# A change to a kernel

A Trainium2 kernel in Tile for eight cores. Each change is traced through the code before it is run; then its result is given, and at the end why.

## The inputs

From the reference program:

~~~python
D_MODEL = 1024
BATCH = 1
SEQ = 1024
DEPTH = 1
CHUNK = 64
D_MIX = D_MODEL
D_HGRN = D_MIX // 2
D_CONV = D_MIX - D_HGRN
HGRN_HEAD_DIM = 128
HGRN_HEADS = D_HGRN // HGRN_HEAD_DIM
CONV_WIDTH = 3
CONV_GROUPS = 8
EPS = 1e-6
IN_COLS = 4 * D_HGRN + 4 * D_CONV
kernel_name = "hgrn2_shortconv_parallel_hybrid"
_drawn_inputs = setup_float32
def setup_float32(seed: int = 0) -> dict:
    key = jax.random.key(0)
    ks = jax.random.split(key, 9)
    f32 = jnp.float32
    x = jax.random.normal(ks[0], (BATCH, SEQ, D_MODEL), f32)
    norm_gain = 1.0 + 0.02 * jax.random.normal(ks[1], (DEPTH, D_MODEL), f32)
    w_in = jax.random.normal(ks[2], (DEPTH, D_MODEL, IN_COLS), f32) * D_MODEL ** -0.5
    lb_logits = 1.0 + 0.1 * jax.random.normal(ks[3], (DEPTH + 1, D_HGRN), f32)
    conv_w = jax.random.normal(ks[4], (DEPTH, CONV_WIDTH, D_CONV), f32) * CONV_WIDTH ** -0.5
    hgrn_norm_gain = 1.0 + 0.02 * jax.random.normal(ks[5], (DEPTH, D_HGRN), f32)
    conv_norm_gain = 1.0 + 0.02 * jax.random.normal(ks[6], (DEPTH, D_CONV), f32)
    w_out = jax.random.normal(ks[7], (DEPTH, D_MIX, D_MODEL), f32) * D_MIX ** -0.5
    final_norm_gain = 1.0 + 0.02 * jax.random.normal(ks[8], (D_MODEL,), f32)
    return {"x": x, "norm_gain": norm_gain, "w_in": w_in, "lb_logits": lb_logits,
            "conv_w": conv_w, "hgrn_norm_gain": hgrn_norm_gain,
            "conv_norm_gain": conv_norm_gain, "w_out": w_out,
            "final_norm_gain": final_norm_gain}
def setup_float32(seed=0):
    import zlib
    import numpy as np
    out = dict(_drawn_inputs(seed))
    spreads = {}
    factors = {}
    for name, (base, spread) in spreads.items():
        noise = np.random.default_rng([zlib.crc32(name.encode()), seed]).standard_normal(out[name].shape)
        drawn = base * np.exp(spread * noise) if base else spread * noise
        out[name] = __import__('jax').numpy.asarray(drawn.astype(out[name].dtype))
    for name, factor in factors.items():
        out[name] = (out[name] * factor).astype(out[name].dtype)
    return out
def setup_inputs():
    return {k: jnp.asarray(v).astype(jnp.bfloat16) for k, v in setup_float32(0).items()}
~~~

## The kernel

This version passes the check below.

~~~python
import ml_dtypes
import numpy as np
import concourse.bass as bass
import concourse.tile as tile
from concourse import mybir
from concourse.kernels.custom_comms.operand import DstId, remote_transfer
from concourse.libnrt import (
    TRN2_NUM_CORES_PER_NODE,
    PhysicalAddress,
    get_dma_mask_from_physical,
    logical_to_physical_core_id,
)
NODE = TRN2_NUM_CORES_PER_NODE
FP = mybir.dt.float32
BF = mybir.dt.bfloat16
ACT = mybir.ActivationFunctionType
ALU = mybir.AluOpType
P = 128
T = 512
EPS = 1e-6
def input_shard_spec():
    heads = ("core_b", "hbm")
    return {
        "x": (None, "core_a", None),
        "lb_logits": (None, heads),
        "conv_w": (None, None, heads),
        "hgrn_norm_gain": (None, heads),
        "conv_norm_gain": (None, heads),
    }
def _peer(node, lg, rank):
    src = logical_to_physical_core_id(lg, node, trn_type="TRN2")
    dst = logical_to_physical_core_id(lg - lg % 8 + rank, node, trn_type="TRN2")
    pa = PhysicalAddress.from_phys(dst)
    return DstId(rid=pa.rid, pnc=pa.pnc), get_dma_mask_from_physical(src, dst)
def _pick(mask, taken, n):
    free = [e for e in range(16) if (mask & ~taken) >> e & 1][:n]
    assert len(free) == n
    return sum(1 << e for e in free)
def kernel(tc: tile.TileContext, ins: dict, outs: list) -> None:
    nc = tc.nc
    x = ins["x"][0]
    w_in = ins["w_in"][0]
    w_out = ins["w_out"][0]
    out = outs[0][0]
    eye = np.eye(P, dtype=np.float32)
    s = np.arange(P)
    tri = (s[:, None] % 64 <= s[None, :64]).astype(np.float32)
    blk = (s[:, None] // 64 == s[None, :] // 64).astype(np.float32) / 64.0
    ctab = nc.inline_tensor(np.concatenate([eye, tri, blk], axis=1).astype(ml_dtypes.bfloat16), name="ctab")
    with (
        tc.sbuf_pool(name="sb", bufs=1) as sb,
        tc.psum_pool(name="ps", bufs=8) as ps,
    ):
        def bank(shape, dt=FP, name="bank"):
            return ps.tile(shape, dt, name=name, tag="bank")
        E = mybir.EngineType
        ms = tc.manual_schedule(engines={E.Activation, E.PE, E.DVE, E.Pool})
        ms.__enter__()
        nc.scalar.preload_act_table_set("silu_and_others")
        xt = []
        h_t = nc.tensor.partition_id() % 4
        for m in range(4):
            xm = sb.tile([P, 1024], BF, name=f"x{m}")
            nc.sync.dma_start(out=xm[:], in_=x[m * P : (m + 1) * P, :])
            xt.append(xm)
        rows = sb.tile([16, P], BF, name="rows")
        cst = sb.tile([P, 320], BF, name="cst")
        warm = sb.tile([P, T], BF, name="warm")
        nc.vector.memset(rows[:], 0.0)
        nc.vector.memset(warm[:], 0.0)
        nc.scalar.dma_start(out=cst[:], in_=ctab[:, :])
        nc.scalar.dma_start(out=rows[0:8, :], in_=ins["norm_gain"][0].rearrange("(r c) -> r c", c=P))
        nc.scalar.dma_start(out=rows[10:12, :], in_=ins["lb_logits"][:, :])
        nc.gpsimd.dma_start(out=rows[8:9, :], in_=ins["hgrn_norm_gain"][:, :])
        nc.gpsimd.dma_start(out=rows[9:10, :], in_=ins["conv_norm_gain"][:, :])
        nc.gpsimd.dma_start(out=rows[12:15, :], in_=ins["conv_w"][0])
        ident = cst[:, 0:128]
        tri2 = cst[:, 128:192]
        blkones = cst[:, 192:320]
        pid = nc.sync.partition_id()
        h_s = pid % 4
        col = dict(q=0, f=1, i=2, za=3, u=4, b=5, c=6, zb=7)
        order = ["f", "i", "q", "u", "c", "b", "za", "zb"]
        w_v = w_in.rearrange("(k p) c -> p k c", p=P)
        W = {}
        for g in order:
            wg = sb.tile([P, 8, P], BF, name=f"w_{g}")
            nc.sync.dma_start(out=wg[:], in_=w_v[:, :, bass.ds(h_s * P + col[g] * 512, P)])
            W[g] = wg
        wo = sb.tile([P, 8, 1024], BF, name="wo")
        def load_wo(ab):
            for sl in range(4):
                row = ((h_g + sl) % 4) * P + ab * 512
                nc.gpsimd.dma_start(out=wo[:, 4 * ab + sl, :], in_=w_out[bass.ds(row, P), :])
        xr = sb.tile([P, 1024], BF, name="xr")
        nc.sync.dma_start(out=xr[:], in_=x[bass.ds(h_s * P, P), :])
        fg = sb.tile([P, 1024], BF, name="fg")
        nc.sync.dma_start(out=fg[:], in_=ins["final_norm_gain"][None, :].to_broadcast([P, 1024]))
        hh = sb.tile([P, 8, 2], BF, name="hh")
        s_in = sb.tile([P, P], BF, name="s_in")
        mix_in = [sb.tile([P, 3, P], BF, name=f"mix_in{i}") for i in range(2)]
        rb = sb.tile([P, 8, 1024], BF, name="rb")
        coll = tc.collective(
            replica_groups=[list(range(8))],
            shared_outs=[hh[:], s_in[:], mix_in[0][:], mix_in[1][:], rb[:]],
            sems=12,
        )
        cc = coll.__enter__()
        sem_x, sem_s = cc.sems[:2]
        sem_m = cc.sems[2:4]
        sem_o = [None] + list(cc.sems[4:11])
        sem_h = cc.sems[11]
        def arms():
            for arm in tc.SwitchCoreId([mybir.EngineType.Pool], n=4 * NODE):
                yield arm.node_id_4 & 1, arm.logical, arm.logical % 8
        zero = sb.tile([P, P], BF, name="zero")
        nc.gpsimd.memset(zero[:], 0.0)
        ones = sb.tile([P, P], BF, name="ones")
        nc.vector.memset(ones[:], 1.0 / P)
        unit = sb.tile([P, P], BF, name="unit")
        nc.vector.memset(unit[:], 1.0)
        nhalf = sb.tile([P, 1], FP, name="nhalf")
        nc.gpsimd.memset(nhalf[:], -0.5)
        epst = sb.tile([P, 1], FP, name="epst")
        nc.vector.memset(epst[:], EPS)
        reset = sb.tile([P, 2, P], BF, name="reset")
        nc.vector.memset(reset[:], 1.0)
        nc.vector.memset(reset[:, :, 0:1], 0.0)
        sc = sb.tile([P, 4, P], BF, name="sc")
        nc.vector.memset(sc[:], 0.0)
        par = sb.tile([P, 16], FP, name="par")
        lbd = sb.tile([P, 4], FP, name="lbd")
        nfb = sb.tile([P, 1], FP, name="nfb")
        gain_a, gain_b = par[:, 8:9], par[:, 9:10]
        fa, fb = lbd[:, 2:3], lbd[:, 3:4]
        cw = par[:, 12:15]
        hT = sb.tile([P, 8, T], BF, name="hT")
        ss = sb.tile([P, 8], FP, name="ss")
        rs = sb.tile([P, 4], FP, name="rs")
        diag = [sb.tile([P, P], BF, name=f"diag{m}") for m in range(4)]
        junk = [sb.tile([P, 1024], BF, name=f"junk{m}") for m in range(4)]
        hx = sb.tile([P, 8, 2], BF, name="hx")
        wb = bank([P, T])
        def spin(n):
            for _ in range(n):
                nc.tensor.matmul(wb[:], warm[:, 0:P], warm[:], start=True, stop=True)
        spin(3)
        CUT = 640
        def stat_act(m):
            nc.scalar.activation(junk[m][:, 0:CUT], xt[m][:, 0:CUT], ACT.Square, scale=1.0 / 32, accum_out=ss[:, m : m + 1])
        def stat_dve(m):
            nc.vector.scalar_tensor_tensor(
                junk[m][:, CUT:], xt[m][:, CUT:], 1.0 / 1024, xt[m][:, CUT:], ALU.mult, ALU.mult, accum_out=ss[:, m + 4 : m + 5])
        def stat_end(m):
            c = ss[:, m : m + 1]
            nc.vector.tensor_scalar(c, c, ss[:, m + 4 : m + 5], EPS, ALU.add, ALU.add)
            nc.gpsimd.tensor_tensor(rs[:, m : m + 1], c, nhalf[:], ALU.pow)
        def mkdiag(m):
            nc.vector.tensor_scalar(diag[m][:], ident, rs[:, m : m + 1], None, ALU.mult)
        pp = bank([P, 16], BF)
        def trans(tp, m):
            for k in range(8):
                nc.tensor.matmul(
                    tp[k // 2][:, k % 2, (m % 2) * P : (m % 2 + 1) * P], xt[m][:, k * P : (k + 1) * P], ident, start=True, stop=True)
        def evac_dve(pair, tp, j):
            sl = slice(pair * 256, (pair + 1) * 256)
            nc.vector.tensor_tensor(
                hT[:, 2 * j : 2 * j + 2, sl], tp[j][:], par[:, 2 * j : 2 * j + 2].unsqueeze(2).to_broadcast([P, 2, 256]), ALU.mult)
        def evac_act(pair, tp, j):
            sl = slice(pair * 256, (pair + 1) * 256)
            for i in range(2):
                k = 2 * j + i
                nc.scalar.activation(hT[:, k, sl], tp[j][:, i, :], ACT.Copy, scale=par[:, k : k + 1])
        th = sb.tile([P, T], FP, name="th")
        lf = sb.tile([P, T], FP, name="lf")
        kk = sb.tile([P, T], FP, name="kk")
        b = sb.tile([P, 4, P], FP, name="b")
        be = sb.tile([P, 4, P], FP, name="be")
        enb = sb.tile([P, T], FP, name="enb")
        eb = sb.tile([P, 4, P], FP, name="eb")
        kinv = sb.tile([P, T], BF, name="kinv")
        flat = lambda ap: ap.rearrange("p a c -> p (a c)")
        rsb = sb.tile([P, T], BF, name="rsb")
        tp0 = [bank([P, 2, 256]) for _ in range(4)]
        tp1 = [bank([P, 2, 256]) for _ in range(4)]
        for m in range(2):
            stat_act(m)
            stat_dve(m)
            stat_end(m)
            trans(tp0, m)
        nc.tensor.transpose(pp[:], rows[:], cst[0:16, 0:16])
        stat_act(2)
        stat_dve(2)
        nc.vector.tensor_copy(par[:], pp[:])
        evac_dve(0, tp0, 0)
        evac_act(0, tp0, 2)
        stat_end(2)
        mkdiag(0)
        evac_dve(0, tp0, 1)
        evac_act(0, tp0, 3)
        nc.vector.tensor_sub(lbd[:, 0:1], par[:, 10:11], par[:, 11:12])
        nc.scalar.activation(lbd[:, 1:2], lbd[:, 0:1], ACT.Tanh, scale=0.5)
        trans(tp1, 2)
        trans(tp1, 3)
        stat_dve(3)
        stat_act(3)
        mkdiag(1)
        stat_end(3)
        h_g = nc.gpsimd.partition_id() % 4
        load_wo(0)
        evac_dve(1, tp1, 0)
        evac_act(1, tp1, 2)
        evac_dve(1, tp1, 1)
        evac_act(1, tp1, 3)
        mkdiag(2)
        mkdiag(3)
        nc.vector.tensor_scalar(lbd[:, 2:3], lbd[:, 1:2], 0.25, 0.75, ALU.mult, ALU.add)
        nc.vector.tensor_scalar(lbd[:, 3:4], lbd[:, 1:2], -0.25, 0.25, ALU.mult, ALU.add)
        nc.vector.tensor_scalar(nfb[:], fb, -1.0, None, ALU.mult)
        rs_ps = [bank([P, 256]) for _ in range(2)]
        f_ps = [bank([P, 256]) for _ in range(2)]
        korder = [0, 1, 4, 5, 2, 3, 6, 7]
        def proj_f(hf):
            for k in korder:
                nc.tensor.matmul(f_ps[hf][:], W["f"][:, k, :], hT[:, k, hf * 256 : (hf + 1) * 256], start=(k == 0), stop=(k == 7))
        def rs_rows(hf):
            for m in (2 * hf, 2 * hf + 1):
                nc.tensor.matmul(rs_ps[hf][:, (m % 2) * P : (m % 2 + 1) * P], unit[:], diag[m][:], start=True, stop=True)
        def tanh_f(hf):
            sl = slice(hf * 256, (hf + 1) * 256)
            nc.vector.tensor_tensor(th[:, sl], f_ps[hf][:], rsb[:, sl], ALU.mult)
            nc.scalar.activation(th[:, sl], th[:, sl], ACT.Tanh, scale=0.5)
        def save_rs(hf):
            nc.scalar.copy(rsb[:, hf * 256 : (hf + 1) * 256], rs_ps[hf][:])
        v_ps = bank([P, 4, P])
        def proj_v(ms_):
            for m in ms_:
                for k in range(8):
                    nc.tensor.matmul(v_ps[:, m, :], hT[:, k, m * P : (m + 1) * P], W["i"][:, k, :], start=(k == 0), stop=(k == 7))
        proj_f(0)
        rs_rows(0)
        save_rs(0)
        for k in korder:
            nc.tensor.matmul(f_ps[1][:], W["f"][:, k, :], hT[:, k, 256:], start=(k == 0), stop=(k == 7))
            if k == 3:
                rs_rows(1)
        save_rs(1)
        tanh_f(0)
        proj_v(range(4))
        tanh_f(1)
        nc.vector.tensor_tensor(hx[:], hT[:, :, 510:512], rsb[:, 510:512].unsqueeze(1).to_broadcast([P, 8, 2]), ALU.mult)
        for node, lg, r in arms():
            dst, mask = _peer(node, lg, r ^ 4)
            cc.remote_dma_fused([remote_transfer(
                dst_ids=[dst], dma_engine_mask=_pick(mask, 0, 4), remote_sem=sem_x.sem,
                src=flat(hx[:]) if r < 4 else zero[:, 0:16], dst=flat(hh[:]))])
        hn = sb.tile([P, 8, T], BF, name="hn")
        for k in range(4):
            nc.gpsimd.tensor_tensor(hn[:, k, :], hT[:, k, :], rsb[:], ALU.mult)
        cc.wait_inc(sem_x, 4, acquire=[hh[:]])
        def proj_k(acc, g, ks, rhs):
            for k in ks:
                nc.tensor.matmul(acc, W[g][:, k, :], rhs(k), start=(k == 0), stop=(k == 7))
        def raw(k):
            return hT[:, k, :]
        def full(k):
            return hn[:, k, :]
        nc.scalar.preload_act_table_set("natural_log_exp_and_others")
        halves = [(slice(h * 256, (h + 1) * 256), slice(2 * h, 2 * h + 2)) for h in range(2)]
        for sl, s2 in halves:
            nc.scalar.activation(lf[:, sl], th[:, sl], ACT.Ln, bias=fa, scale=fb)
            nc.vector.tensor_scalar(kk[:, sl], th[:, sl], nfb[:], fb, ALU.mult, ALU.add)
        for k in range(4, 8):
            nc.vector.tensor_tensor(hn[:, k, :], hT[:, k, :], rsb[:], ALU.mult)
        v = sb.tile([P, 4, P], BF, name="v")
        for m in range(4):
            nc.scalar.activation(v[:, m, :], v_ps[:, m, :], ACT.Copy, scale=rs[:, m : m + 1])
        q_ps = bank([P, T])
        proj_k(q_ps[:], "q", range(8), raw)
        for sl, s2 in halves:
            nc.vector.tensor_tensor_scan(flat(b[:, s2, :]), flat(reset[:]), lf[:, sl], 0.0, ALU.mult, ALU.add)
            nc.vector.tensor_tensor(be[:, s2, :], b[:, s2, :], b[:, s2, 63:64].to_broadcast([P, 2, P]), ALU.subtract)
        for sl, s2 in halves:
            nc.scalar.activation(enb[:, sl], flat(be[:, s2, :]), ACT.Exp, scale=-1.0)
            nc.vector.tensor_mul(kinv[:, sl], kk[:, sl], enb[:, sl])
        nc.scalar.activation(flat(eb[:]), flat(be[:]), ACT.Exp)
        e63 = sb.tile([P, 4], FP, name="e63")
        nc.scalar.activation(e63[:], b[:, :, 63], ACT.Exp)
        u_p = bank([P, T])
        proj_k(u_p[:], "u", range(8), raw)
        c_p = bank([P, T])
        def proj_c(ks):
            for k in ks:
                nc.tensor.matmul(c_p[:], W["c"][:, k, :], hn[:, k, :], start=(k == 4), stop=(k == 3))
        proj_c([4])
        kT_ps = bank([P, 4, P], BF)
        for m in range(4):
            nc.tensor.transpose(kT_ps[:, m, :], kinv[:, m * P : (m + 1) * P], ident)
        proj_c([5, 6, 7, 0])
        kT = sb.tile([P, 4, P], BF, name="kT")
        nc.scalar.copy(kT[:], kT_ps[:])
        us = sb.tile([P, T + 2], BF, name="us")
        ur = sb.tile([P, T], FP, name="ur")
        nc.scalar.copy(ur[:], u_p[:])
        nc.gpsimd.tensor_tensor(us[:, 2:], ur[:], rsb[:], ALU.mult)
        ebr = sb.tile([P, T], FP, name="ebr")
        nc.vector.tensor_mul(ebr[:], flat(eb[:]), rsb[:])
        qd = sb.tile([P, 4, P], BF, name="qd")
        nc.vector.tensor_mul(flat(qd[:]), q_ps[:], ebr[:])
        G = sb.tile([P, 4], FP, name="G")
        nc.vector.tensor_mul(G[:, 0:3], eb[:, 0:3, 127], e63[:, 1:4])
        up = bank([P, 4, P])
        for m in range(4):
            nc.tensor.matmul(up[:, m, :], kT[:, m, :], v[:, m, :], start=True, stop=True)
        proj_c([1, 2, 3])
        X = [None]
        t0 = sb.tile([P, P], FP, name="t0")
        nc.vector.tensor_copy(t0[:], up[:, 0, :])
        tcur = t0[:]
        pf = sb.tile([P, 4], FP, name="pf")
        nc.gpsimd.tensor_copy(pf[:, 0:1], e63[:, 0:1])
        for m in range(3):
            xm = sb.tile([P, P], BF, name=f"X{m + 1}")
            tn = sb.tile([P, P], FP, name=f"t{m + 1}")
            nc.vector.scalar_tensor_tensor(tn[:], tcur, G[:, m : m + 1], up[:, m + 1, :], ALU.mult, ALU.add)
            nc.scalar.activation(xm[:], tcur, ACT.Copy, scale=G[:, m : m + 1])
            X.append(xm)
            tcur = tn[:]
            nc.gpsimd.tensor_tensor(pf[:, m + 1 : m + 2], pf[:, m : m + 1], G[:, m : m + 1], ALU.mult)
        s_end = sb.tile([P, P], BF, name="s_end")
        nc.vector.tensor_scalar(s_end[:], tcur, eb[:, 3, 127:128], None, ALU.mult)
        for node, lg, r in arms():
            dst, mask = _peer(node, lg, r ^ 4)
            cc.remote_dma_fused([remote_transfer(
                dst_ids=[dst], dma_engine_mask=_pick(mask, 0, 8), remote_sem=sem_s.sem,
                src=s_end[:] if r < 4 else zero[:], dst=s_in[:])])
        cc.wait_inc(sem_s, 8, acquire=[s_in[:]])
        sd_ps = bank([P, 4, 64])
        sf_ps = bank([64, 4, 64])
        for m in range(4):
            lo, hi = kinv[:, m * P : m * P + 64], kinv[:, m * P + 64 : (m + 1) * P]
            nc.tensor.matmul(sd_ps[0:64, m, :], lo, qd[:, m, 0:64], start=True, stop=True)
            nc.tensor.matmul(sd_ps[64:128, m, :], hi, qd[:, m, 64:], start=True, stop=True)
            nc.tensor.matmul(sf_ps[:, m, :], lo, qd[:, m, 64:], start=True, stop=True)
        nc.scalar.copy(sc[0:64, :, 64:], sf_ps[:])
        qf = sb.tile([P, 4, P], BF, name="qf")
        nc.gpsimd.tensor_tensor(qf[:], qd[:], pf[:].unsqueeze(2).to_broadcast([P, 4, P]), ALU.mult)
        load_wo(1)
        hal = bank([P, 2, 2])
        for gi, g in enumerate(("u", "c")):
            for k in range(8):
                nc.tensor.matmul(hal[:, gi, :], W[g][:, k, :], hh[:, k, :], start=(k == 0), stop=(k == 7))
        cu = sb.tile([P, T + 2], BF, name="cu")
        nc.vector.tensor_mul(cu[:, 2:], c_p[:], us[:, 2:])
        nc.vector.tensor_copy(us[:, 0:2], hal[:, 0, :])
        nc.vector.tensor_mul(cu[:, 0:2], hal[:, 1, :], us[:, 0:2])
        y1 = sb.tile([P, T], FP, name="y1")
        nc.scalar.activation(y1[:], cu[:, 0:T], ACT.Copy, scale=cw[:, 0:1])
        for lo in (0, 64):
            part = slice(lo, lo + 64)
            nc.vector.tensor_tensor(
                sc[part, :, part], sd_ps[part], tri2[part].unsqueeze(1).to_broadcast([64, 4, 64]), ALU.mult)
        y2 = sb.tile([P, T], FP, name="y2")
        nc.vector.scalar_tensor_tensor(y2[:], cu[:, 1 : T + 1], cw[:, 1:2], y1[:], ALU.mult, ALU.add)
        y3 = sb.tile([P, T], FP, name="y3")
        nc.vector.scalar_tensor_tensor(y3[:], cu[:, 2 : T + 2], cw[:, 2:3], y2[:], ALU.mult, ALU.add)
        b_p = bank([P, T])
        proj_k(b_p[:], "b", range(5), full)
        o_ps = bank([P, T])
        for m in range(4):
            nc.tensor.matmul(o_ps[:, m * P : (m + 1) * P], v[:, m, :], sc[:, m, :], start=(m == 0), stop=False, skip_group_check=True)
        for m in range(1, 4):
            nc.tensor.matmul(o_ps[:, m * P : (m + 1) * P], X[m][:], qd[:, m, :], start=False, stop=False, skip_group_check=True)
        proj_k(b_p[:], "b", range(5, 8), full)
        nc.tensor.matmul(o_ps[:], s_in[:], flat(qf[:]), start=False, stop=True, skip_group_check=True)
        sq_a = sb.tile([P, T], BF, name="sq_a")
        nc.scalar.activation(sq_a[:], o_ps[:], ACT.Square)
        yb = sb.tile([P, T], BF, name="yb")
        nc.vector.tensor_mul(yb[:], b_p[:], y3[:])
        sq_b = sb.tile([P, T], BF, name="sq_b")
        nc.vector.tensor_mul(sq_b[:], yb[:], yb[:])
        ms_p = [bank([P, T]) for _ in range(2)]
        zb_p = [bank([P, 256]) for _ in range(2)]
        def proj_zb(hf, ks):
            for k in ks:
                nc.tensor.matmul(
                    zb_p[hf][:], W["zb"][:, k, :], hn[:, k, hf * 256 : (hf + 1) * 256], start=(k == 0), stop=(k == 7))
        za_p = bank([P, T])
        proj_k(za_p[:], "za", range(1), full)
        nc.tensor.matmul(ms_p[0][:], ones[:], sq_a[:], start=True, stop=True)
        proj_k(za_p[:], "za", range(1, 4), full)
        nc.tensor.matmul(ms_p[1][:], blkones, sq_b[:], start=True, stop=True)
        proj_k(za_p[:], "za", range(4, 8), full)
        proj_zb(0, range(8))
        proj_zb(1, range(8))
        rn = [sb.tile([P, T], FP, name=f"rn{ab}") for ab in range(2)]
        on = [sb.tile([P, T], BF, name=f"on{ab}") for ab in range(2)]
        sz_b = sb.tile([P, T], BF, name="sz_b")
        mix = [sb.tile([P, T], BF, name=f"mix{h}") for h in range(2)]
        def send_mix(ab):
            for node, lg, r in arms():
                tr, taken = [], 0
                for slot in range(3):
                    j = (r - slot - 1) % 4
                    dst, mask = _peer(node, lg, (r & 4) + j)
                    m = _pick(mask, taken, 4)
                    taken |= m
                    tr.append(remote_transfer(
                        dst_ids=[dst], dma_engine_mask=m, remote_sem=sem_m[ab].sem,
                        src=mix[ab][:, j * P : (j + 1) * P], dst=mix_in[ab][:, slot, :]))
                cc.remote_dma_fused(tr)
        for ab in range(2):
            nc.scalar.activation(rn[ab][:], ms_p[ab][:], ACT.Ln, bias=epst[:])
            nc.scalar.activation(rn[ab][:], rn[ab][:], ACT.Exp, scale=-0.5)
        nc.vector.scalar_tensor_tensor(on[0][:], o_ps[:], gain_a, rn[0][:], ALU.mult, ALU.mult)
        nc.vector.scalar_tensor_tensor(on[1][:], yb[:], gain_b, rn[1][:], ALU.mult, ALU.mult)
        nc.scalar.preload_act_table_set("silu_and_others")
        sz_a = sb.tile([P, T], BF, name="sz_a")
        for hf in range(2):
            sl = slice(hf * 256, (hf + 1) * 256)
            nc.scalar.activation(sz_a[:, sl], za_p[:, sl], ACT.Silu)
            nc.vector.tensor_mul(mix[0][:, sl], on[0][:, sl], sz_a[:, sl])
        send_mix(0)
        for hf in range(2):
            sl = slice(hf * 256, (hf + 1) * 256)
            nc.scalar.activation(sz_b[:, sl], zb_p[hf][:], ACT.Silu)
            nc.vector.tensor_mul(mix[1][:, sl], on[1][:, sl], sz_b[:, sl])
        send_mix(1)
        nc.scalar.preload_act_table_set("natural_log_exp_and_others")
        pid_a = nc.scalar.partition_id()
        for ab in range(2):
            cc.wait_inc(sem_m[ab], 12, acquire=[mix_in[ab][:]])
        y = sb.tile([P, 1024], BF, name="y")
        yss = sb.tile([P, 9], FP, name="yss")
        yj = sb.tile([P, 1024], BF, name="yj")
        yo = sb.tile([P, 1024], BF, name="yo")
        cols = [slice(n * 256, (n + 1) * 256) for n in range(4)]
        acc = [bank([P, c.stop - c.start]) for c in cols]
        for a, c in zip(acc, cols):
            nc.tensor.matmul(a[:], ident, xr[:, c], start=True, stop=False)
        for ab in range(2):
            for a, c in zip(acc, cols):
                nc.tensor.matmul(a[:], mix[ab][:, bass.ds(h_t * P, P)], wo[:, 4 * ab, c], start=False, stop=False)
        for a, c in zip(acc, cols):
            for h in range(3):
                nc.tensor.matmul(a[:], mix_in[0][:, h, :], wo[:, 1 + h, c], start=False, stop=False)
        for n, (a, c) in enumerate(zip(acc, cols)):
            for h in range(3):
                nc.tensor.matmul(a[:], mix_in[1][:, h, :], wo[:, 5 + h, c], start=False, stop=(h == 2))
            nc.scalar.activation(yj[:, c], a[:], ACT.Square, accum_out=yss[:, n : n + 1])
        def gain(n):
            nc.vector.tensor_tensor(y[:, cols[n]], acc[n][:], fg[:, cols[n]], ALU.mult)
        gain(0)
        nc.vector.tensor_scalar(yss[:, 4:5], yss[:, 0:1], 1.0 / 1024, EPS, ALU.mult, ALU.add)
        gain(1)
        for n in (1, 2):
            nc.vector.scalar_tensor_tensor(yss[:, 4 + n : 5 + n], yss[:, n : n + 1], 1.0 / 1024, yss[:, 3 + n : 4 + n], ALU.mult, ALU.add)
        gain(2)
        gain(3)
        nc.scalar.activation(yss[:, 7:8], yss[:, 3:4], ACT.Ln, scale=1.0 / 1024, bias=yss[:, 6:7])
        nc.scalar.activation(yss[:, 8:9], yss[:, 7:8], ACT.Exp, scale=-0.5)
        lr = [slice(0, 512), slice(512, 1024)]
        for c in lr:
            nc.vector.tensor_scalar(yo[:, c], y[:, c], yss[:, 8:9], None, ALU.mult)
        ms.__exit__(None, None, None)
        for node, lg, r in arms():
            if r == 0:
                for c, sem in zip(lr, (sem_h, sem_o[1])):
                    cc.wait_inc(sem, 16, acquire=[rb[:, 1, c]])
                for k in range(2, 8):
                    cc.wait_inc(sem_o[k], 8 if k in (4, 5, 6) else 16, acquire=[rb[:, k, :]])
            else:
                hop = 3 if r == 7 else 0
                dst, mask = _peer(node, lg, hop)
                mask = _pick(mask, 0, 16 if r < 4 else 8)
                def send(src, to, sem):
                    cc.remote_dma_fused([remote_transfer(
                        dst_ids=[dst], dma_engine_mask=mask, remote_sem=sem.sem, src=src, dst=to)])
                if r == 1:
                    for c, sem in zip(lr, (sem_h, sem_o[r])):
                        send(yo[:, c], rb[:, r, c], sem)
                else:
                    send(yo[:], rb[:, r, :], sem_o[r])
                if r == 3:
                    cc.wait_inc(sem_o[7], 8, acquire=[rb[:, 7, :]])
                    send(rb[:, 7, :], rb[:, 7, :], sem_o[7])
        coll.__exit__(None, None, None)
        def store(eng, idx, k, c, src):
            eng.dma_start(out=out[k * P : (k + 1) * P, c], in_=src, cond=(idx == 0))
        full_row = slice(0, 1024)
        store(nc.sync, pid, 0, lr[0], yo[:, lr[0]])
        store(nc.scalar, pid_a, 0, lr[1], yo[:, lr[1]])
        for c in lr:
            store(nc.sync, pid, 1, c, rb[:, 1, c])
        for k in (2, 4, 5, 3, 6, 7):
            eng, idx = (nc.sync, pid) if k in (2, 3, 7) else (nc.scalar, pid_a)
            store(eng, idx, k, full_row, rb[:, k, :])
~~~

## The check

Each version is built for the chip and then run in the instruction-level simulator with its race detector on. The run must end, and the outputs must be finite and agree with the reference within bounds. A version can fail by a data race, a semaphore race, a deadlock, NaN or inf, wrong values, a read of memory that it has not written, or a refusal by the build. The simulator fills memory that was never written with NaN and refuses most reads of bytes that still belong to an earlier tile. Tile gives a tile its slot at its first write; tiles of one tag take their slots in the order in which the code first writes them, while other ready work may be reordered; a deadlock over slots is found when the kernel is built.

## Change 1, to the kernel above

~~~diff
--- before.py
+++ after.py
@@ -80,22 +80,17 @@
         pid = nc.sync.partition_id()
         h_s = pid % 4
         col = dict(q=0, f=1, i=2, za=3, u=4, b=5, c=6, zb=7)
-        order = ["f", "i", "q", "u", "c", "b", "za", "zb"]
         w_v = w_in.rearrange("(k p) c -> p k c", p=P)
-        W = {}
-        for g in order:
-            wg = sb.tile([P, 8, P], BF, name=f"w_{g}")
-            nc.sync.dma_start(out=wg[:], in_=w_v[:, :, bass.ds(h_s * P + col[g] * 512, P)])
-            W[g] = wg
+        W = {g: sb.tile([P, 8, P], BF, name=f"w_{g}") for g in col}
+        def load_w(g):
+            nc.sync.dma_start(out=W[g][:], in_=w_v[:, :, bass.ds(h_s * P + col[g] * 512, P)])
+        for g in ("f", "i", "q", "u", "c"):
+            load_w(g)
         wo = sb.tile([P, 8, 1024], BF, name="wo")
         def load_wo(ab):
             for sl in range(4):
                 row = ((h_g + sl) % 4) * P + ab * 512
                 nc.gpsimd.dma_start(out=wo[:, 4 * ab + sl, :], in_=w_out[bass.ds(row, P), :])
-        xr = sb.tile([P, 1024], BF, name="xr")
-        nc.sync.dma_start(out=xr[:], in_=x[bass.ds(h_s * P, P), :])
-        fg = sb.tile([P, 1024], BF, name="fg")
-        nc.sync.dma_start(out=fg[:], in_=ins["final_norm_gain"][None, :].to_broadcast([P, 1024]))
         hh = sb.tile([P, 8, 2], BF, name="hh")
         s_in = sb.tile([P, P], BF, name="s_in")
         mix_in = [sb.tile([P, 3, P], BF, name=f"mix_in{i}") for i in range(2)]
@@ -198,17 +193,15 @@
         mkdiag(0)
         evac_dve(0, tp0, 1)
         evac_act(0, tp0, 3)
-        nc.vector.tensor_sub(lbd[:, 0:1], par[:, 10:11], par[:, 11:12])
         nc.scalar.activation(lbd[:, 1:2], lbd[:, 0:1], ACT.Tanh, scale=0.5)
         trans(tp1, 2)
         trans(tp1, 3)
         stat_dve(3)
         stat_act(3)
+        nc.vector.tensor_sub(lbd[:, 0:1], par[:, 10:11], par[:, 11:12])
         mkdiag(1)
+        evac_dve(1, tp1, 0)
         stat_end(3)
-        h_g = nc.gpsimd.partition_id() % 4
-        load_wo(0)
-        evac_dve(1, tp1, 0)
         evac_act(1, tp1, 2)
         evac_dve(1, tp1, 1)
         evac_act(1, tp1, 3)
@@ -254,6 +247,13 @@
             cc.remote_dma_fused([remote_transfer(
                 dst_ids=[dst], dma_engine_mask=_pick(mask, 0, 4), remote_sem=sem_x.sem,
                 src=flat(hx[:]) if r < 4 else zero[:, 0:16], dst=flat(hh[:]))])
+        nc.vector.memset(W["b"][:, 0, 0:1], 0.0)
+        for g in ("b", "za", "zb"):
+            load_w(g)
+        xr = sb.tile([P, 1024], BF, name="xr")
+        nc.sync.dma_start(out=xr[:], in_=x[bass.ds(h_s * P, P), :])
+        fg = sb.tile([P, 1024], BF, name="fg")
+        nc.sync.dma_start(out=fg[:], in_=ins["final_norm_gain"][None, :].to_broadcast([P, 1024]))
         hn = sb.tile([P, 8, T], BF, name="hn")
         for k in range(4):
             nc.gpsimd.tensor_tensor(hn[:, k, :], hT[:, k, :], rsb[:], ALU.mult)
@@ -343,8 +343,10 @@
             nc.tensor.matmul(sd_ps[64:128, m, :], hi, qd[:, m, 64:], start=True, stop=True)
             nc.tensor.matmul(sf_ps[:, m, :], lo, qd[:, m, 64:], start=True, stop=True)
         nc.scalar.copy(sc[0:64, :, 64:], sf_ps[:])
+        h_g = nc.gpsimd.partition_id() % 4
         qf = sb.tile([P, 4, P], BF, name="qf")
         nc.gpsimd.tensor_tensor(qf[:], qd[:], pf[:].unsqueeze(2).to_broadcast([P, 4, P]), ALU.mult)
+        load_wo(0)
         load_wo(1)
         hal = bank([P, 2, 2])
         for gi, g in enumerate(("u", "c")):
@@ -386,9 +388,9 @@
                 nc.tensor.matmul(
                     zb_p[hf][:], W["zb"][:, k, :], hn[:, k, hf * 256 : (hf + 1) * 256], start=(k == 0), stop=(k == 7))
         za_p = bank([P, T])
-        proj_k(za_p[:], "za", range(1), full)
+        proj_k(za_p[:], "za", range(3), full)
         nc.tensor.matmul(ms_p[0][:], ones[:], sq_a[:], start=True, stop=True)
-        proj_k(za_p[:], "za", range(1, 4), full)
+        proj_k(za_p[:], "za", range(3, 4), full)
         nc.tensor.matmul(ms_p[1][:], blkones, sq_b[:], start=True, stop=True)
         proj_k(za_p[:], "za", range(4, 8), full)
         proj_zb(0, range(8))
~~~

### Trace

1. The diff, hunk by hunk.
   - Hunk 1: the eight `W` tiles come from a comprehension over `col`. `load_w` issues the sync DMA for f, i, q, u, c only. The `xr` and `fg` tiles and loads leave this place.
   - Hunk 2: `tensor_sub` into `lbd[:, 0:1]` moves from before the Tanh activation to after `stat_act(3)`. `evac_dve(1, tp1, 0)` moves ahead of `stat_end(3)`. `h_g` and `load_wo(0)` leave.
   - Hunk 3: a DVE memset of `W["b"][:, 0, 0:1]`, then loads of b, za, zb, `xr` and `fg`, after the `sem_x` send.
   - Hunk 4: `h_g` and `load_wo(0)` now sit around `qf`, before `load_wo(1)`.
   - Hunk 5: the za accumulation is split 3/1/4 instead of 1/3/4 around the two `ms_p` matmuls.

2. Hunk 1, names and slots. Do eight tiles made in one comprehension alias under `bufs=1`? Each has its own name, `w_q` to `w_zb`. The list `diag = [sb.tile([P, P], BF, name=f"diag{m}") ...]` has the same form, and its four tiles are all written before `rs_rows` in the code, so a name likely gives a slot of its own. The byte total is unchanged: eight tiles of 8*128*2 = 2048 bytes per partition, plus `xr` and `fg` at 2048 each, as before. Closed by the names.

3. Hunk 1, column indices. For f the slice starts at `h_s * 128 + 512`, and for zb at `h_s * 128 + 3584`. With h_s = 3, zb ends at 3584 + 384 + 128 = 4096 = `IN_COLS`. All eight keys are loaded: five here and three in hunk 3. No index moved.

4. Hunk 2, `lbd`. The new program order is:
   - `nc.scalar.activation(lbd[:, 1:2], lbd[:, 0:1], ACT.Tanh, scale=0.5)`
   - `trans(tp1, 2)`, `trans(tp1, 3)`, `stat_dve(3)`, `stat_act(3)`
   - `nc.vector.tensor_sub(lbd[:, 0:1], par[:, 10:11], par[:, 11:12])`

   Who writes `lbd[:, 0:1]` before the Tanh reads it? The tile is made by `lbd = sb.tile([P, 4], FP, name="lbd")` with no memset beside it; the memsets nearby go to `reset`, `sc`, `epst`, `nhalf`, `ones`, `unit` and `zero`. The other accesses to `lbd` are the writes of columns 2 and 3 from `lbd[:, 1:2]`, which come later, and the views `fa` and `fb`, which only name columns 2 and 3. The one writer of column 0 is the moved subtraction.

5. Could the scheduler place the subtraction first all the same? Dependencies are recorded from the order in which instructions are traced. The activation is traced first, so its read of column 0 has no producer. The later subtraction is a write after that read, which must wait for the activation to finish. `tc.manual_schedule` also names both Activation and DVE, but it fixes only each engine's own order. Even apart from that, the write-after-read edge forbids the order that would repair the value. The read therefore precedes the only write on every schedule.

6. What does the read meet? `lbd` gets its slot at its first write, which is this same Tanh instruction's write to column 1. Column 0 of that slot has no earlier write from this tile. The pool has one slot per name, and no earlier `lbd` tile exists whose bytes could supply a value. The read lands on memory that was never written, filled with NaN.

7. How far would it travel if the read went through? Tanh of NaN goes to `lbd[:, 1:2]`, then through `0.25 * t + 0.75` and `-0.25 * t + 0.25` to `fa` and `fb`, then to `nfb`, `lf` and `kk`, and so into the state and the outputs. The Trainium skill's ScalarE table page gives NaN inputs a special result per function, but that concerns a value already fetched. The unwritten read comes first and NaN downstream is its consequence.

8. Rest of hunk 2. DVE now runs `stat_dve(3)`, subtraction, `mkdiag(1)`, `evac_dve(1, tp1, 0)`, `stat_end(3)`. The evacuation needs `tp1[0]` from the two `trans` calls and `par[:, 0:2]`, both produced earlier. `stat_end(3)` needs `ss[:, 3:4]` and `ss[:, 7:8]`, also produced earlier. `mkdiag(3)` needs `rs[:, 3:4]`, whose `pow` still precedes it. Nothing in the slots of tag `bank` changes: `tp1` is still first written after `pp`. No fault there.

9. Hunk 3, the memset. `W["b"][:, 0, 0:1]` is one bf16 element per partition in SBUF, legal for DVE. Does the zero survive? The load of b covers the whole tile and is traced after, so the write-after-write dependency makes the DMA follow it. The first reader is `proj_k(b_p[:], "b", range(5), full)`, much later. Closed by `load_w("b")`.

10. Hunk 3, could the gate hang? The sync queue now waits for a DVE memset after `hx`. `hx` needs `hT` and `rsb`, fed by x and the constants, and it stands behind the f products in the fixed order of PE and DVE. The x, f, i, q, u, c loads were issued earlier on sync, so nothing needed for that memset sits behind the gated load. `xr` is read by the final `ident` matmuls and `fg` by `gain`, both after the new loads. No cycle.

11. Hunk 4. `load_wo` closes over `h_g`, now assigned before both calls. With h_g = 3 the rows for sl = 0 to 3 are 384, 0, 128, 256, plus 512 for ab = 1, giving at most 896 + 128 = 1024. All eight `wo` slices are written before the `acc` matmuls read them. The Pool instructions before that place do not read `h_g`. Closed.

12. Hunk 5. The za group runs k = 0, 1, 2, then `ms_p[0]`, k = 3, `ms_p[1]`, then 4 to 7. `start` falls only on k = 0 and `stop` on k = 7, so all eight terms arrive once. The intervening matmuls write their own banks, since two live tiles never share one, so their clearing of written bits cannot reach `za_p`. First-write order stays `za_p`, `ms_p[0]`, `ms_p[1]`, `zb_p`.

13. Weighing. The one fault is the Tanh read of `lbd[:, 0:1]` ahead of its only writer, certain on every schedule and reached early, before any transfer between cores. The gated weight loads, the moved `wo` loads and the new za split hold. NaN in the outputs would be the second symptom of the same read. The forecast is a failure as a read of memory never written.

Verdict before the run: it reads memory that it has not written, or goes out of bounds (chance of passing: 3 in 100).

### Result

The version read memory that it had not written, or went out of bounds.

~~~text
concourse.bass_interp.WorkerFailure: Worker process crashed during simulation: 1 (exit code 1), 2 (exit code 1), 3 (exit code 1), 4 (exit code 1), 5 (exit code 1), 6 (exit code 1), 7 (exit code 1), 8 (exit code 1)
Worker 1 raised RuntimeError: Attempt to read data for sbuf tensor lbd_164 (id: 35) accessed memory that's uninitialized
(The other workers' errors are in this exception's `raised`, and on stderr.)
~~~

## Trying a fix

Steps 4 to 6 of the trace found this fault. The message's uninitialized sbuf tensor lbd_164 (id 35), reported by worker 1, is the `lbd` tile, whose column 0 the Tanh reads ahead of the moved `tensor_sub`. All eight workers exit with code 1; only worker 1's text is printed.

~~~diff
--- before.py
+++ after.py
@@ -194,5 +194,4 @@
         evac_dve(0, tp0, 1)
         evac_act(0, tp0, 3)
-        nc.scalar.activation(lbd[:, 1:2], lbd[:, 0:1], ACT.Tanh, scale=0.5)
         trans(tp1, 2)
         trans(tp1, 3)
@@ -200,4 +199,5 @@
         stat_act(3)
         nc.vector.tensor_sub(lbd[:, 0:1], par[:, 10:11], par[:, 11:12])
+        nc.scalar.activation(lbd[:, 1:2], lbd[:, 0:1], ACT.Tanh, scale=0.5)
         mkdiag(1)
         evac_dve(1, tp1, 0)
~~~

The subtraction keeps its new place after `stat_act(3)`, and the Tanh now follows it, so column 0 is written before it is read. The readers of `lbd[:, 1:2]` come after both `evac_act(1, ...)` calls, and no tile or bank is added. ScalarE waits for one DVE result whose inputs are ready, so no cycle arises. The remaining risk is a fault that the early crash hid, in the gated weight loads or the moved `wo` loads; both trace as sound. Chance of passing: 90 in 100.

The patched version passed the check.

The run confirms that the read of column 0 is cured and that the hunks pass together; none was tested alone, and the patched version was not run on a chip. The only wait between engines that the patch adds is the Tanh's wait for the subtraction. The moved subtraction is kept. The patch gives up the Tanh's place before `stat_act(3)` in ScalarE's order; putting the subtraction back before the Tanh would also mend it, at the cost of that part of the change.

## Why change 1 failed

The deciding rule comes from the code and Tile's dependency tracking: a read traced before its only writer has nothing to wait for, and the later write must wait for the read. The check supplies the ban on unwritten memory. Before the change, the subtraction stood directly before the Tanh.

A chip would be harmed too (not run): ScalarE would compute from whatever bytes lie there, and `fa` and `fb` come from that result.

The trace in hindsight. Steps 4 to 6 decided it and hold. The recounts of steps 3, 11 and 12 agree with the code: zb ends at 3584 + 384 + 128 = 4096, the highest `wo` row slice ends at 512 + 384 + 128 = 1024, and the za split still covers k = 0 to 7 once each.

Step 2's name-to-slot argument is an inference from the code and Tile's default tags. The failing run settles only the `lbd` read. The patched version keeps the gated weight loads, the moved `wo` loads and the za split, and its pass shows that they hold together in the simulator, not each alone.

To carry over. When a change moves a write or a read, on one engine or across two, check that every read of those bytes still has its write before it in program order: Tile orders accesses to the same bytes as traced and does not put a later write before an earlier read.
